# Two-layer transformer backbone with sink attention, differential attention and mixture of experts

A Trainium2 kernel in raw Bass, and a series of changes to it. Each change is traced through the code, then its result is given.

The kernel keeps the residual in `RES` and streams weights in blocks of 2048 words per partition through `WRAW`. ScalarE copies each block to `WHI`, VectorE writes the rest to `WLO`, and TensorE, outside the conditioning rows, multiplies in three terms: high by high, high by low and low by high. The stages are conditioning rows, mixing with sink attention, a gated FFN, differential attention and routed experts, each with norms before or after. Buffers made by `area` share the same SBUF bytes in different phases, and `ps` holds the eight PSUM banks. Hand-written semaphores such as `used`, `hi_done`, `lo_done`, `act_done` and `asp_lo` order the engines.

## The inputs

The reference program's inputs, by name, type and shape:

~~~text
x: float32 [1, 256, 1024]
c: float32 [1, 1024]
ctx: float32 [1, 256, 1024]
c_ctx: float32 [1024]
ada_w: float32 [2, 1024, 6144]
ada_b: float32 [2, 6144]
norm_g: float32 [2, 4, 1024]
mix_in_w: float32 [1, 1024, 1280]
mix_out_w: float32 [1, 1024, 1024]
win_sink: float32 [1, 8]
diff_qkv_w: float32 [1, 1024, 3072]
diff_out_w: float32 [1, 1024, 1024]
diff_lambda: float32 [1, 4, 64]
diff_subln_g: float32 [1, 128]
ffn_in_w: float32 [1, 1024, 5632]
ffn_out_w: float32 [1, 2816, 1024]
router_w: float32 [1, 1024, 8]
expert_in_w: float32 [1, 8, 1024, 7168]
expert_out_w: float32 [1, 8, 3584, 1024]
~~~

## The kernel

This version passes the check below. Parts that the changes do not touch are left out, as marked.

~~~python
from contextlib import ExitStack
import math
import numpy as np
import concourse.bass as bass
from concourse import mybir
F32 = mybir.dt.float32
F32R = mybir.dt.float32r
I32 = mybir.dt.int32
ACT = mybir.ActivationFunctionType
ALU = mybir.AluOpType
AX_X = mybir.AxisListType.X
P = 128
D = 1024
DK = D // P
SEQ = 256
TILES = 4
XT = 2
EPS = 1e-6
NEG = -1e30
HD = 64
FFN = 2816
FG = FFN // 256
NE = 8
ED = 3584
EJ = ED // 512
SCALE = HD ** -0.5
LAM_INIT = 0.8 - 0.6 * math.exp(-0.3)
RAW = 6
SPL = 3
BLK = 2048
ADA_CH = 12
B_ADA0 = 0
B_MIXIN = 8
B_ATT0 = 13
B_MIXOUT = 37
B_FFNIN = 41
B_FFNOUT = B_FFNIN + 2 * FG
B_QKV = B_FFNOUT + FG
B_ATT1 = B_QKV + 12
B_DOUT = B_ATT1 + 16
B_MOE = B_DOUT + 4
IN_BLOCKS = 4 * EJ
OUT_BLOCKS = ED // 256
EB = IN_BLOCKS + OUT_BLOCKS
assert EB % RAW == 0 and EB % SPL == 0
ATT0_CHUNKS = [2, 2, 2, 2, 1, 1, 1, 1]
T_ID, T_TRI, T_ROPE, T_DFT = 0, 128, 384, 576
T_MOE = T_DFT + 1280
T_ALL = T_MOE + 128 * 3 + 16
def constant_tables():
    t = np.zeros((P, T_ALL), np.float64)
    r = np.arange(P)
    t[:, T_ID:T_ID + P] = np.eye(P)
    t[:, T_TRI:T_TRI + P] = np.where(r[None, :] > r[:, None], NEG, 0)
    t[:, T_TRI + P:T_TRI + 2 * P] = np.where(r[None, :] < r[:, None], NEG, 0)
# ... lines 56 to 76 left out
    t[:, T_MOE + 3 * P:] = np.tile(np.arange(8) - 8, 2)[None, :]
    return t.astype(np.float32)
def backbone(nc, x, c, ctx_in, c_ctx, ada_w, ada_b, norm_g, mix_in_w, mix_out_w, win_sink, diff_qkv_w,
             diff_out_w, diff_lambda, diff_subln_g, ffn_in_w, ffn_out_w, router_w, expert_in_w,
             expert_out_w, tables, out):
    stack = ExitStack()
    def sb(name, shape, dt=F32):
        return stack.enter_context(nc.sbuf_tensor(name, shape, dt))
    RES = sb("residual", [P, TILES, D])
    WRAW = sb("w_raw", [P, RAW, BLK])
    WHI = sb("w_hi", [P, SPL, BLK], F32R)
    WLO = sb("w_lo", [P, SPL, BLK], F32R)
    ID = sb("ident", [P, P])
    CST = sb("cond_stationary", [P, DK, P], F32R)
    MROW = sb("mod_rows", [40, 2, P])
    COL = sb("mod_cols", [P, 40])
    ACOL = sb("scale_cols", [P, 2, DK])
    SS = sb("sumsq", [P, 16])
    MS = sb("meansq", [P, 16])
    STD = sb("std", [P, 16])
    Y0 = sb("rstd0", [P, 16])
    Y1 = sb("rstd_tmp", [P, 16])
    RSTD = sb("rstd", [P, 16])
    SINK = sb("sink", [P, 8])
    MX = sb("row_max", [P, 4])
    NEGM = sb("neg_max", [P, 4])
    TS = sb("sink_shifted", [P, 4])
    ES = sb("sink_exp", [P, 4])
    SUMS = sb("row_sums", [P, 4])
    RL = sb("row_recip", [P, 4])
    NRL = sb("row_recip_lam", [P, 4])
    LAM = sb("lam", [P, 4])
    GSUB = sb("subln_col", [P, 2])
    CNT = sb("overflow", [1, 1], I32)
    RW = sb("router", [P, DK, NE])
    LG = sb("logits", [P, 10, XT, NE])
    G9 = sb("gates", [P, XT, NE])
    PA = sb("pos_assign", [P, NE + 1, 2, XT])
    CUR = sb("cur_pa", [P, 2, XT])
    GS = sb("gate_slot", [P, 1])
    def area(*specs):
        with ExitStack() as s:
            return [s.enter_context(nc.sbuf_tensor(n, sh, dt)) for n, sh, dt in specs]
    W0 = 8192
    HT, WORK, MODB, T2 = area(("h_t", [P, 2, DK, 512], F32R), ("work", [P, 12288], F32),
                              ("mod_buf", [P, 1536], F32), ("tables", [P, 512], F32))
    _, ASP = area(("pad_a", [P, W0 + 12288], F32), ("act_split", [P, 2, 2, 512], F32R))
    ZT, P1, PT1 = area(("z_t1", [P, 2, DK, 256], F32R), ("p1", [P, 4, 512], F32), ("pt1", [P, 4, 256], F32))
    (HTE, YS, PTR, YACC, ONEHOT, SIL, TM) = area(
        ("h_te", [P, 2, DK, P], F32R), ("y_split", [P, 2, D], F32R), ("onehot_t", [P, 2 * P], F32R),
        ("y_acc", [P, XT, D], F32), ("onehot", [P, XT, P], F32), ("silu_g", [P, 2, 512], F32),
        ("moe_tables", [P, 400], F32))
    _, ACTT, ACTN, HN = area(("pad_b", [P, W0 + 4096], F32), ("act_t", [P, 2, ED // P, P], F32R),
                             ("act_n", [P, 2, 512], F32), ("h_nat", [P, XT, D], F32))
    _, HTF = area(("pad_c", [P, W0 + 4096], F32), ("h_tf", [P, DK, 256], F32))
    def work(off, *dims):
        n = int(np.prod(dims))
        v = WORK[:, off:off + n]
        if len(dims) == 1:
            return v
        names = "abcd"[:len(dims)]
        return v.rearrange(f"p ({' '.join(names)}) -> p {' '.join(names)}",
                           **{k: d for k, d in zip(names[1:], dims[1:])})
    F_N = work(0, TILES, 512)
    V0 = work(2048, TILES, P)
# ... lines 142 to 145 left out
    DFT = work(9216, 1280)
    AT0 = work(5120, 2, 512)
    K_N = work(6144, TILES, P)
    ROT0 = work(6656, 512)
    QROT = work(10496, 512)
    Q_N = work(7168, TILES, 512)
    ACTF = work(0, FFN // P, 512)
    SILF = work(11264, 2, 512)
# ... lines 154 to 156 left out
    NAT = work(10240, TILES, 512)
    OA = work(10240, XT, D)
    ROT1 = MODB[:, 0:512]
    XN = {0: work(5120, TILES, D), 1: work(0, TILES, D), 2: work(0, TILES, D)}
    TF = {0: work(0, 2, 512), 1: work(4096, 2, 512), 2: work(4096, 2, 512)}
    POST = {0: (work(5120, 2, D), work(7168, D), work(8192, D), work(9216, D)),
# ... lines 163 to 165 left out
    SCB, SHB, NGB = work(0, D), work(1024, D), work(2048, D)
    MR, BI, SH = MODB[0:2, 0:512], MODB[0:2, 512:1024], MODB[0:2, 1024:1536]
    TRI, ROPE = T2[:, 0:256], T2[:, 256:448]
    UPPER, ONES, IOTA, IOTA8 = TM[:, 0:P], TM[:, P:2 * P], TM[:, 2 * P:3 * P], TM[:, 3 * P:3 * P + 16]
    mod = nc.dram_tensor("mod_scratch", [2, 2, 6 * D], F32, kind="Internal").ap()
    ps = stack.enter_context(nc.psum_tensor("ps", [P, 8, 512], F32))
    def sem(name):
        return stack.enter_context(nc.semaphore(name))
# ... lines 174 to 193 left out
    def cols512(w, k0, c0):
        return [(w[k0 * P:(k0 + 4) * P, c0:c0 + 512].rearrange("(k p) n -> p k n", p=P), (4, 512), 0, P)]
    def rows256(w, k0):
        return [(w[k0 * P:(k0 + 2) * P, 0:D].rearrange("(k p) n -> p k n", p=P), (2, D), 0, P)]
    def ada_chunk(q):
        w = ada_w[q // ADA_CH]
        return [cols512(w, 4 * h, 512 * (q % ADA_CH)) for h in range(2)]
# ... lines 201 to 226 left out
    def slot_view(slot, dims, p0, pn):
        v = WRAW[p0:p0 + pn, slot, :]
        if len(dims) == 4:
            return v.rearrange("p (k u n) -> p k u n", k=dims[0], u=2)[:, :, dims[3], :]
        return v.rearrange("p (k n) -> p k n", k=dims[0])
# ... lines 232 to 235 left out
    def moe_base(rnd):
        return B_MOE + NE * EB * rnd
    def moe_landed(rnd, x_, i):
        s = (B_MOE + i) % RAW
        firsts = [j for j in range(EB) if (B_MOE + j) % RAW == s]
        per = sum(16 * moe_parts(j) for j in firsts)
        upto = sum(16 * moe_parts(j) for j in firsts if j <= i)
        return total[s] + rnd * NE * per + x_ * per + upto
    def moe_parts(i):
        return 2 if i < IN_BLOCKS else 1
    ATT0_U = [B_ATT0 + 2 * sum(ATT0_CHUNKS[:g]) for g in range(9)]
    ATT1_U = [B_ATT1 + 2 * g for g in range(9)]
    def ada_end(q):
        if q < 4:
            return 2 * q + 2
        return (B_ATT0 + 2 * (q - 4) if q < 16 else B_ATT1 + 2 * (q - 16)) + 2
# ... lines 252 to 289 left out
    def _(pool):
# ... lines 291 to 293 left out
        def bias(q):
            if q:
                pool.wait_ge(ada_row, q)
            src = ada_b[q // ADA_CH:q // ADA_CH + 1, 512 * (q % ADA_CH):512 * (q % ADA_CH) + 512]
            pool.dma_start(BI, src.broadcast_to([2, 512])).then_inc(bias_in, 16)
        def store(q):
            pool.wait_ge(ada_row, q + 1)
            dst = mod[q // ADA_CH, :, 512 * (q % ADA_CH):512 * (q % ADA_CH) + 512]
            pool.dma_start(dst, MR).then_inc(mod_stored, 16)
        def mod_rows(s):
            layer, piece, gi, need = [(0, 0, 0, 4), (0, 3, 2, 10), (1, 0, 0, 16)][s]
            pool.wait_ge(mod_stored, 16 * need)
            if s == 2:
                pool.wait_ge(cols_tr, 1)
            for st in range(2):
                src = mod[layer, st, piece * D:(piece + 2) * D].rearrange("(k p) -> k p", p=P)
                pool.dma_start(MROW[16 * st:16 * st + 16, s % 2, :], src).then_inc(rows_in[s], 16)
            pool.dma_start(MROW[32:40, s % 2, :], norm_g[layer, gi].rearrange("(k p) -> k p", p=P)).then_inc(rows_in[s], 16)
        def gate_rows(p):
            layer, piece, gi = [(0, 2, 1), (0, 5, 3), (1, 2, 1), (1, 5, 3)][p]
            gb, ngb = POST[p][0], POST[p][1]
            for st in range(gb.shape[1]):
                src = mod[layer, st:st + 1, piece * D:(piece + 1) * D]
                pool.dma_start(gb[:, st, :], src.broadcast_to([P, D])).then_inc(gate_in, 16)
            pool.dma_start(ngb, norm_g[layer, gi:gi + 1, :].broadcast_to([P, D])).then_inc(gate_in, 16)
# ... lines 319 to 322 left out
        pool.dma_start(GSUB[:, 0:1], diff_subln_g.rearrange("a p -> p a")).then_inc(small_in, 16)
        pool.dma_start(RW[:], router_w[0].rearrange("(k p) e -> p k e", p=P)).then_inc(small_in, 16)
        for q in range(4):
            store(q)
# ... lines 327 to 337 left out
        gate_rows(0)
        pool.wait_ge(used, B_FFNOUT + 5)
        gate_rows(1)
        pool.wait_ge(used, B_QKV)
        pool.dma_start(ROPE, tables[:, T_ROPE:T_ROPE + 192]).then_inc(tab_in, 16)
        lam_row = diff_lambda.rearrange("a b d -> a (b d)")
# ... lines 344 to 360 left out
    def _(act):
        at = [0]
        def hi_upto(n):
            for b in range(at[0], min(n, B_MOE)):
                act.wait_ge(landed[b % RAW], land_at[b])
                if b >= SPL:
                    act.wait_ge(used, b - SPL + 1)
                act.activation(WHI[:, b % SPL, :], WRAW[:, b % RAW, :], ACT.Copy).then_inc(hi_done, 1)
            at[0] = max(at[0], n)
        def sqrt(ev, n):
            act.wait_ge(ms_ready, ev + 1)
            act.activation(STD[:, 0:n], MS[:, 0:n], ACT.Sqrt).then_inc(std_ready, 1)
        def shift(q):
            act.wait_ge(used, ada_end(q))
            if q:
                act.wait_ge(ada_row, q)
            act.activation(SH, ps[32:34, 7, :], ACT.Copy).then_inc(ada_shift, 1)
        def norm_hi(s, u):
            for k in range(DK):
                hi_upto(u + SPL)
                act.wait_ge(tf_ready, s * DK + k + 1)
                act.activation(HT[:, 0, k, :], TF[s][:, k % 2, :], ACT.Copy).then_inc(ht_hi, 1)
        def squares(p, tiles, base):
            for t in range(tiles):
                if base + t:
                    act.wait_ge(sq_done, base + t)
                act.activation(POST[p][3].rearrange("p (a b) -> p a b", a=2), ps[:, t::4, :], ACT.Square,
                               accum_out=SS[:, t:t + 1]).then_inc(sq_done, 1)
        act.wait_ge(crow_in, 48)
        act.activation(MROW[0:16, 1, :], MROW[0:16, 0, :], ACT.Silu).then_inc(crow_silu, 1)
        act.wait_ge(cond_tr, 1)
        act.wait_ge(dch, 1)
        act.activation(CST[:, :, 0:2], ps[:, 7, 0:16].rearrange("p (s k) -> p k s", s=2),
                       ACT.Copy).then_inc(cond_hi, 1)
        hi_upto(SPL)
        for q in range(4):
            hi_upto(2 * q + 2 + SPL)
            shift(q)
        sqrt(0, 4)
        norm_hi(0, B_MIXIN)
        hi_upto(B_MIXIN + 2 + SPL)
        act.wait_ge(used, B_MIXIN + 2)
        act.activation(F_N, ps[:, 0:4, :], ACT.Copy).then_inc(f_copied, 1)
        hi_upto(B_MIXIN + 4 + SPL)
        act.wait_ge(used, B_MIXIN + 4)
        for t in range(2, 4):
            ins = act.activation(Q_N[:, t, :].rearrange("p (j g d) -> p g j d", g=2, j=4),
                                 ps[:, 4 + t, :].rearrange("p (g j d) -> p g j d", g=2, j=4), ACT.Copy)
        ins.then_inc(q_ctx, 1)
        hi_upto(B_MIXIN + 5 + SPL)
        act.wait_ge(used, B_MIXIN + 5)
        act.activation(K_N[:, 2:4, :], ps[:, 2:4, 0:P], ACT.Copy)
        act.activation(V0[:, 2:4, :], ps[:, 2:4, P:2 * P], ACT.Copy).then_inc(kv_ctx, 1)
        for n in range(9):
            if n < 8:
                act.wait_ge(dft1, n + 1)
                if n >= 2:
                    act.wait_ge(dft2, n - 1)
                act.activation(AT0[:, n % 2, :], ps[:, 4 + n % 2, :], ACT.Copy).then_inc(at_ready, 1)
            if n >= 1:
                u = n - 1
                act.wait_ge(dft2, u + 1)
                act.activation(HT[:, 0, u % 4, 256 * (u // 4):256 * (u // 4) + 256], ps[:, 6 + u % 2, 0:256],
                               ACT.Copy).then_inc(z_hi, 1)
        act.wait_ge(qk_tr, 1)
        act.activation(KT0, ps[:, 0, :], ACT.Copy).then_inc(qk_evac, 1)
        for j in range(4):
            act.wait_ge(qk_tr, j + 2)
            act.activation(QT0[:, j, :], ps[:, (j + 1) % 4, :], ACT.Copy).then_inc(qk_evac, 1)
        qn = 4
        for g in range(8):
# ... lines 432 to 444 left out
            for c_ in range(0, nk // P, 2):
                act.wait_ge(p_tr, base + c_ + 1)
                act.activation(PT0[:, c_, :], ps[:, 4, :], ACT.Copy).then_inc(pt_even, 1)
            if ATT0_CHUNKS[g] == 2:
                hi_upto(u + 4 + SPL)
# ... lines 450 to 453 left out
            act.activation(HT[HD * kv:HD * kv + HD, 0, 4:8, t * P:t * P + P],
                           ps[HD * kv:HD * kv + HD, 6, :].rearrange("p (j q) -> p j q", j=4),
                           ACT.Copy).then_inc(z_hi, 1)
        hi_upto(B_MIXOUT + SPL)
        hi_upto(B_MIXOUT + 2 + SPL)
        hi_upto(B_FFNIN + SPL)
        act.wait_ge(used, B_FFNIN)
        squares(0, 4, 0)
        sqrt(1, 4)
        sqrt(2, 4)
        norm_hi(1, B_FFNIN)
        for i in range(FG):
            hi_upto(B_FFNIN + 2 * i + 1 + SPL)
            hi_upto(B_FFNIN + 2 * i + 2 + SPL)
            act.wait_ge(used, B_FFNIN + 2 * i + 2)
            if i:
                act.wait_ge(act_done, i)
            b0 = 4 * (i % 2)
            act.activation(SILF, ps[:, b0:b0 + 2, :], ACT.Silu).then_inc(silu_done, 1)
        for k in range(2 * FG):
            act.wait_ge(act_done, k // 2 + 1)
            if k >= 2:
                act.wait_ge(asp_half, k // 2) if k % 2 == 0 else act.wait_ge(used, B_FFNOUT + (k - 1) // 2)
            act.activation(ASP[:, 0, k % 2, :], ACTF[:, k, :], ACT.Copy).then_inc(asp_hi, 1)
            hi_upto(B_FFNOUT + k // 2 + SPL)
        hi_upto(B_QKV + SPL)
        act.wait_ge(used, B_QKV)
        squares(1, 4, 4)
        sqrt(3, 4)
        sqrt(4, 4)
        norm_hi(2, B_QKV)
        def nat_evac_q(n):
            act.wait_ge(nat_tr, n + 1)
            b0 = 4 * (n % 2)
            if n < 2:
                act.activation(QT1[:, 4 * n:4 * n + 4, :],
                               ps[:, b0 + 2:b0 + 4, :].rearrange("p b (j t) -> p (b j) t", j=2),
                               ACT.Copy).then_inc(nat_evac, 1)
            else:
                act.activation(KT1[:, 4 * (n - 2):4 * (n - 2) + 4, :], ps[:, b0:b0 + 4, :],
                               ACT.Copy).then_inc(nat_evac, 1)
        for n in range(6):
            b0 = 4 * (n % 2)
            hi_upto(B_QKV + 2 * n + 1 + SPL)
            hi_upto(B_QKV + 2 * n + 2 + SPL)
            act.wait_ge(used, B_QKV + 2 * n + 2)
            if n in (2, 3):
                act.wait_ge(nat_tr, n)
                act.activation(NAT[:, 2:4, :], ps[:, b0 + 2:b0 + 4, :], ACT.Copy).then_inc(nat_ctx, 1)
            if n >= 4:
                act.activation(V1[:, 0:2, 512 * (n - 4):512 * (n - 4) + 512], ps[:, b0:b0 + 2, :],
                               ACT.Copy).then_inc(v_even, 1)
            if 1 <= n <= 4:
                nat_evac_q(n - 1)
        act.wait_ge(lam_dve, 1)
        act.activation(LAM[:, 2:4], LAM[:, 0:2], ACT.Exp).then_inc(lam_exp, 1)
        for g in range(8):
# ... lines 511 to 523 left out
            act.activation(PT1[:, 0:2, :], ps[:, 4, :].rearrange("p (c q) -> p c q", c=2),
                           ACT.Copy).then_inc(pt_even, 1)
        sqrt(5, 16)
        act.wait_ge(lam_dve, 2)
# ... lines 528 to 531 left out
        hi_upto(B_DOUT + 2 + SPL)
        act.wait_ge(used, B_MOE)
        squares(2, 2, 8)
        sqrt(6, 2)
        sqrt(7, 2)
        act.wait_ge(h_tr, 1)
        act.activation(HTF[:].rearrange("p (b j) t -> p b (j t)", b=4), ps[:, 0:4, :], ACT.Copy).then_inc(h_evac, 1)
        act.wait_ge(d_ready, 1)
        act.activation(LG[:, 9, :, 0:1], LG[:, 9, :, 1:2], ACT.Exp).then_inc(e_ready, 1)
        def experts(rnd):
            base = moe_base(rnd)
            def hte(e):
                act.wait_ge(gather_rdy, 9 * rnd + e + 1)
                act.activation(HTE[:, 0, :, :], ps[:, 2:4, :].rearrange("p b (k s) -> p (b k) s", k=4),
                               ACT.Copy).then_inc(hte_hi, 1)
            def yhi(n, end):
                act.wait_ge(used, end)
                act.wait_ge(gs_done, n)
                act.activation(YS[:, 0, :].rearrange("p (a b) -> p a b", a=2), ps[:, 4:6, :], ACT.Copy,
                               scale=GS[:, 0:1]).then_inc(y_hi, 1)
            hte(0)
            with act.Fori(0, NE) as e:
                J = EJ * NE * rnd + e * EJ
                for i in range(EB):
                    s = (B_MOE + i) % RAW
                    act.wait_ge(landed[s], moe_landed(rnd, e, i))
                    act.wait_ge(used, base + e * EB + (i - SPL + 1))
                    act.activation(WHI[:, (B_MOE + i) % SPL, :], WRAW[:, s, :], ACT.Copy).then_inc(hi_done, 1)
                    if i == 2:
                        yhi(9 * rnd + e + 1, base + e * EB)
                    if i == 15:
                        act.wait_ge(ptt_ready, NE * rnd + e + 1)
                        act.activation(PTR[:], ps[:, 7, 0:2 * P], ACT.Copy).then_inc(pt_done, 1)
                    for j in range(EJ):
                        if i == 4 * j + 6:
                            act.wait_ge(used, base + e * EB + (4 * j + 4))
                            if j >= 2:
                                act.wait_ge(act_done, FG + J + (j - 1))
                            act.activation(SIL[:, j % 2, :], ps[:, 2 * (j % 2), :], ACT.Silu).then_inc(silu_done, 1)
                        if i == 4 * j + 9:
                            act.wait_ge(tr_ready, J + (j + 1))
                            act.activation(ACTT[:, 0, 4 * j:4 * j + 4, :],
                                           ps[:, 6, :].rearrange("p (k s) -> p k s", k=4),
                                           ACT.Copy).then_inc(act_hi, 1)
                    if i == 35:
                        hte(e + 1)
# ... lines 578 to 586 left out
    def _(pe):
        def mm(out_, l, r, first, last):
            return pe.matmul(out_, l, r, start=first, stop=last, skip_group_check=True)
        def split3(outs, lh, ll, whs, wls, first, last):
            for n, o in enumerate(outs):
                mm(o, lh, whs[n], first, False)
                mm(o, lh, wls[n], False, False)
            for n, o in enumerate(outs):
                ins = mm(o, ll, whs[n], False, last)
            return ins
        def ada(q, b):
            if q:
                pe.wait_ge(ada_row, q)
            for h in range(2):
                pe.wait_ge(lo_done, b + h + 1)
                for k in range(4):
                    for w in (WHI, WLO):
                        v = w[:, (b + h) % SPL, :].rearrange("p (k n) -> p k n", k=4)
                        ins = mm(ps[:, 7, :], CST[:, 4 * h + k, :], v[:, k, :], h == 0 and k == 0 and w is WHI,
                                 h == 1 and k == 3 and w is WLO)
                ins.then_inc(used, 1)
        def norm_tr_stage(s):
            pe.wait_ge(xn_ready, 4 * s + 4)
            pe.wait_ge(rows_in[s], 48)
            pe.transpose(ps[:, 0, 0:40], MROW[0:40, s % 2, :], ID[0:40, 0:40]).then_inc(cols_tr, 1)
            for k in range(DK):
                if k >= 4:
                    pe.wait_ge(tf_ready, s * DK + k - 3)
                for t in range(TILES):
                    ins = pe.transpose(ps[:, 4 + k % 4, t * P:(t + 1) * P], XN[s][:, t, k * P:(k + 1) * P], ID[:])
                ins.then_inc(norm_tr, 1)
        def linear(b, src, tiles, banks, halves=2):
            for h in range(halves):
                pe.wait_ge(lo_done, b + h + 1)
                wh = WHI[:, (b + h) % SPL, :].rearrange("p (k n) -> p k n", k=4)
                wl = WLO[:, (b + h) % SPL, :].rearrange("p (k n) -> p k n", k=4)
                for k in range(4):
                    kk = 4 * h + k
                    for t in tiles:
                        ins = split3([ps[:, banks + t, :]], src[:, 0, kk, t * P:(t + 1) * P],
                                     src[:, 1, kk, t * P:(t + 1) * P], [wh[:, k, :]], [wl[:, k, :]],
                                     kk == 0, kk == 7)
                ins.then_inc(used, 1)
        pe.wait_ge(crow_silu, 1)
        pe.transpose(ps[:, 7, 0:16], MROW[0:16, 1, :], ID[0:16, 0:16]).then_inc(cond_tr, 1)
        pe.wait_ge(cond_lo, 1)
        for q in range(4):
            ada(q, 2 * q)
        norm_tr_stage(0)
        pe.wait_ge(ht_lo, DK)
        linear(B_MIXIN, HT, range(4), 0)
        linear(B_MIXIN + 2, HT, range(4), 4)
# ... lines 639 to 643 left out
        for t in range(TILES):
            for k in range(DK):
                ins = split3([ps[:, t, 0:256]], HT[:, 0, k, t * P:(t + 1) * P], HT[:, 1, k, t * P:(t + 1) * P],
                             [wh[:, k, :]], [wl[:, k, :]], k == 0, k == 7)
        ins.then_inc(used, 1)
        pe.wait_ge(tab_in, 48)
        pe.wait_ge(q_x, 1)
# ... lines 651 to 699 left out
        for g in range(8):
# ... lines 701 to 707 left out
            for c_ in range(nk):
                if trs + c_ >= 2:
                    n_before = (trs + c_) // 2
                    pe.wait_ge(pt_even if c_ % 2 == 0 else pt_odd, n_before)
                for j in range(4):
                    ins = pe.transpose(ps[:, 4 + c_ % 2, j * P:(j + 1) * P], PR0[:, j, c_ * P:(c_ + 1) * P], ID[:])
# ... lines 714 to 719 left out
            for c_ in range(nk):
                pe.wait_ge(pt_even if c_ % 2 == 0 else pt_odd, (trs - nk) // 2 + c_ // 2 + 1)
                tk = c_ if g < 4 else c_ + 2
                ins = mm(ps[HD * kv:HD * kv + HD, 6, :], V0[:, tk, HD * kv:HD * kv + HD], PT0[:, c_, :],
# ... lines 724 to 728 left out
        norm_tr_stage(1)
        pe.wait_ge(ht_lo, 2 * DK)
        for i in range(FG):
            if i >= 2:
                pe.wait_ge(act_done, i - 1)
            b0 = 4 * (i % 2)
            for h in range(2):
# ... lines 736 to 739 left out
                for k in range(4):
                    kk = 4 * h + k
                    for u in range(2):
                        for f in range(2):
                            o = ps[:, b0 + 2 * u + f, :]
                            mm(o, wh[:, k, u, f * P:(f + 1) * P], HT[:, 0, kk, :], kk == 0, False)
                            mm(o, wh[:, k, u, f * P:(f + 1) * P], HT[:, 1, kk, :], False, False)
                            ins = mm(o, wl[:, k, u, f * P:(f + 1) * P], HT[:, 0, kk, :], False, kk == 7)
                ins.then_inc(used, 1)
        pe.wait_ge(act_done, FG)
        for m in range(FG):
            b = B_FFNOUT + m
            pe.wait_ge(lo_done, b + 1)
            wh = WHI[:, b % SPL, :].rearrange("p (k n) -> p k n", k=4)
            wl = WLO[:, b % SPL, :].rearrange("p (k n) -> p k n", k=4)
            for k in range(2):
                kk = 2 * m + k
                pe.wait_ge(asp_lo, kk + 1)
                for t in range(TILES):
                    ins = split3([ps[:, t, :], ps[:, 4 + t, :]], ASP[:, 0, k, t * P:(t + 1) * P],
                                 ASP[:, 1, k, t * P:(t + 1) * P], [wh[:, 2 * k + n, :] for n in range(2)],
                                 [wl[:, 2 * k + n, :] for n in range(2)], kk == 0, kk == 2 * FG - 1)
                ins.then_inc(asp_half if k == 0 else used, 1)
        norm_tr_stage(2)
        pe.wait_ge(ht_lo, 3 * DK)
        def nat_transposes(n):
            b0 = 4 * (n % 2)
            if n < 2:
                pe.wait_ge(nat_x, n + 1)
                for j in range(4):
                    for t in range(XT):
                        ins = pe.transpose(ps[:, b0 + 2 + j // 2, (j % 2) * 256 + t * P:(j % 2) * 256 + t * P + P],
                                           NAT[:, t, j * P:(j + 1) * P], ID[:])
            else:
                pe.wait_ge(nat_x, n + 1)
                pe.wait_ge(nat_ctx, n - 1)
                for j in range(4):
                    for t in range(TILES):
                        ins = pe.transpose(ps[:, b0 + j, t * P:(t + 1) * P], NAT[:, t, j * P:(j + 1) * P], ID[:])
            ins.then_inc(nat_tr, 1)
# ... lines 780 to 787 left out
        def scores1(g):
            t, hp = g // 4, g % 4
            if g:
                pe.wait_ge(exps, 8 + g)
            else:
                pe.wait_ge(nat_evac, 4)
            for j in range(4):
                h, p0 = 2 * hp + j // 2, HD * (j % 2)
                ins = mm(ps[:, j, :], QT1[p0:p0 + HD, h, t * P:(t + 1) * P], KT1[p0:p0 + HD, h, :], True, True)
            ins.then_inc(scores, 1)
        scores1(0)
        for g in range(8):
# ... lines 800 to 803 left out
            for hb in range(2):
                if g:
                    pe.wait_ge(pt_even if hb == 0 else pt_odd, 12 + g)
                for cc in range(2):
                    for hh in range(2):
# ... lines 809 to 852 left out
        def experts(rnd):
            base = moe_base(rnd)
            def gather(n):
                pe.wait_ge(onehot_rdy, n)
                for k in range(DK):
                    for t in range(XT):
                        ins = mm(ps[:, 2 + k // 4, (k % 4) * P:(k % 4 + 1) * P], HN[:, t, k * P:(k + 1) * P],
                                 ONEHOT[:, t, :], t == 0, t == XT - 1)
                ins.then_inc(gather_rdy, 1)
            def combine(n, i):
                t, h = i // 2, i % 2
                pe.wait_ge(acc_done, n * 4 + (i + 1))
                for q in range(2):
                    ins = mm(ps[:, 7, :], PTR[:, t * P:(t + 1) * P], YS[:, q, 512 * h:512 * h + 512], q == 0, q == 1)
                ins.then_inc(comb_rdy, 1)
            gather(9 * rnd + 1)
            with pe.Fori(0, NE) as e:
                J = EJ * NE * rnd + e * EJ
# ... lines 871 to 931 left out
    def _(dve):
        at = [0]
        links = [0]
        def link(ins):
            links[0] += 1
            ins.then_inc(dch, 1)
            dve.wait_ge(dch, links[0])
        def lo_upto(n):
            for b in range(at[0], min(n, B_MOE)):
                dve.wait_ge(hi_done, b + 1)
                dve.tensor_tensor(WLO[:, b % SPL, :], WRAW[:, b % RAW, :], WHI[:, b % SPL, :].bitcast(F32),
                                  ALU.subtract).then_inc(lo_done, 1)
            at[0] = max(at[0], n)
        def rstd(ev, n, count, lk=link):
            lk(dve.tensor_scalar(MS[:, 0:n], SS[:, 0:n], 1.0 / count, EPS, ALU.mult, ALU.add))
            dve.sem_inc(ms_ready, 1)
            dve.wait_ge(std_ready, ev + 1)
            lk(dve.reciprocal(Y0[:, 0:n], STD[:, 0:n]))
            lk(dve.tensor_tensor(Y1[:, 0:n], Y0[:, 0:n], Y0[:, 0:n], ALU.mult))
            lk(dve.tensor_tensor(Y1[:, 0:n], Y1[:, 0:n], MS[:, 0:n], ALU.mult))
            lk(dve.tensor_scalar(Y1[:, 0:n], Y1[:, 0:n], -0.5, 1.5, ALU.mult, ALU.add))
            lk(dve.tensor_tensor(RSTD[:, 0:n], Y0[:, 0:n], Y1[:, 0:n], ALU.mult))
        def row(q, b):
            dve.wait_ge(ada_shift, q + 1)
            if q:
                dve.wait_ge(mod_stored, 16 * q)
            dve.wait_ge(bias_in, 16 * (q + 1))
            link(dve.tensor_tensor(MR, ps[0:2, 7, :], SH, ALU.add))
            dve.tensor_tensor(MR, MR, BI, ALU.add).then_inc(ada_row, 1)
        def norm(s, ev, u):
            for t in range(TILES):
                link(dve.tensor_tensor_reduce(XN[s][:, t, :], RES[:, t, :], RES[:, t, :], 1.0, 0.0, ALU.mult,
                                              ALU.add, SS[:, t:t + 1]))
            rstd(ev, 4, D)
            for t in range(TILES):
                dve.tensor_scalar(XN[s][:, t, :], RES[:, t, :], RSTD[:, t:t + 1], None,
                                  ALU.mult).then_inc(xn_ready, 1)
            lo_upto(u + SPL)
            dve.wait_ge(cols_tr, s + 1)
            link(dve.tensor_copy(COL[:], ps[:, 0, 0:40]))
            for st in range(2):
                ins = dve.scalar_tensor_tensor(out=ACOL[:, st, :], in0=COL[:, 16 * st + 8:16 * st + 16], scalar=1.0,
                                               in1=COL[:, 32:40], op0=ALU.add, op1=ALU.mult)
            link(ins)
            def low(k):
                dve.wait_ge(ht_hi, s * DK + k + 1)
                dve.tensor_tensor(HT[:, 1, k, :], TF[s][:, k % 2, :], HT[:, 0, k, :].bitcast(F32),
                                  ALU.subtract).then_inc(ht_lo, 1)
            for k in range(DK):
                dve.wait_ge(norm_tr, s * DK + k + 1)
                if k >= 2:
                    dve.wait_ge(ht_lo, s * DK + k - 1)
                for st in range(2):
                    ins = dve.tensor_scalar(TF[s][:, k % 2, 256 * st:256 * st + 256],
                                            ps[:, 4 + k % 4, 256 * st:256 * st + 256], ACOL[:, st, k:k + 1],
                                            COL[:, 16 * st + k:16 * st + k + 1], ALU.mult, ALU.add)
                ins.then_inc(tf_ready, 1)
                if k:
                    low(k - 1)
            low(DK - 1)
        def post(p, ev, tiles, sq_base, gates):
            gb, ngb, tmp, _ = POST[p]
            dve.wait_ge(gate_in, gates)
            for st in range(gb.shape[1]):
                link(dve.tensor_tensor(gb[:, st, :], gb[:, st, :], ngb, ALU.mult))
            dve.wait_ge(sq_done, sq_base + tiles)
            rstd(ev, tiles, D)
            for t in range(tiles):
                link(dve.scalar_tensor_tensor(out=tmp.rearrange("p (a b) -> p a b", a=2), in0=ps[:, t::4, :],
                                              scalar=RSTD[:, t:t + 1],
                                              in1=gb[:, t // 2, :].rearrange("p (a b) -> p a b", a=2),
                                              op0=ALU.mult, op1=ALU.mult))
                link(dve.tensor_tensor(RES[:, t, :], RES[:, t, :], tmp, ALU.add))
                dve.sem_inc(post_done, 1)
        def rotate(dst, src, tile, heads, rot, end=None):
            d5 = dst.rearrange("p (h a s d) -> p h a s d", a=2, s=2, d=16)
            s5 = src.rearrange("p (h a s d) -> p h a s d", a=2, s=2, d=16)
            r5 = rot.rearrange("p (h a s d) -> p h a s d", a=2, s=2, d=16)
            def tab(kind):
                v = ROPE[:, 64 * kind + 32 * tile:64 * kind + 32 * tile + 32].rearrange("p (a d) -> p a d", a=2)
                return v.unsqueeze(1).broadcast_to([P, heads, 2, 16])
            for s_ in range(2):
                dve.tensor_tensor(d5[:, :, :, s_, :], s5[:, :, :, s_, :], tab(0), ALU.mult)
            dve.tensor_tensor(r5[:, :, :, 0, :], s5[:, :, :, 1, :], tab(2), ALU.mult)
            link(dve.tensor_tensor(r5[:, :, :, 1, :], s5[:, :, :, 0, :], tab(1), ALU.mult))
            if end is None:
                link(dve.tensor_tensor(dst, dst, rot, ALU.add))
            else:
                gjd = "p (g j d) -> p g j d"
                link(dve.tensor_tensor(end.rearrange("p (j g d) -> p g j d", g=2, j=4), dst.rearrange(gjd, g=2, j=4),
                                       rot.rearrange(gjd, g=2, j=4), ALU.add))
        link(dve.memset(CST[:].bitcast(F32), 0.0))
        dve.wait_ge(cond_hi, 1)
        dve.tensor_tensor(CST[:, :, 32:34], ps[:, 7, 0:16].rearrange("p (s k) -> p k s", s=2),
                          CST[:, :, 0:2].bitcast(F32), ALU.subtract).then_inc(cond_lo, 1)
        lo_upto(SPL)
        for q in range(4):
            lo_upto(2 * q + 2 + SPL)
            row(q, 2 * q)
        dve.wait_ge(res_in, 64)
        dve.wait_ge(tab_in, 48)
        norm(0, 0, B_MIXIN)
        lo_upto(B_MIXIN + 4 + SPL)
        dve.wait_ge(used, B_MIXIN + 4)
        for t in range(XT):
            rotate(QROT, ps[:, 4 + t, :], t, 8, ROT0, Q_N[:, t, :])
        dve.sem_inc(q_x, 1)
        lo_upto(B_MIXIN + 5 + SPL)
        dve.wait_ge(used, B_MIXIN + 5)
        for t in range(XT):
            rotate(K_N[:, t, :], ps[:, t, 0:P], t, 2, ROT0[:, 0:P])
        dve.tensor_copy(V0[:, 0:2, :], ps[:, 0:2, P:2 * P]).then_inc(kv_x, 1)
        for u in range(8):
            dve.wait_ge(z_hi, u + 1)
            o = HT[:, 0, u % 4, 256 * (u // 4):256 * (u // 4) + 256]
            dve.tensor_tensor(HT[:, 1, u % 4, 256 * (u // 4):256 * (u // 4) + 256], ps[:, 6 + u % 2, 0:256],
                              o.bitcast(F32), ALU.subtract).then_inc(z_lo, 1)
        link(dve.tensor_scalar(SINK[:], SINK[:], -1.0, None, ALU.mult))
        qn = 4
        trs = 0
        for g in range(8):
# ... lines 1053 to 1058 left out
            link(dve.scalar_tensor_tensor(out=NEGM[:], in0=MX[:], scalar=-SCALE, in1=SINK[:, 4 * kv:4 * kv + 4],
                                          op0=ALU.mult, op1=ALU.min))
            dve.tensor_tensor(TS[:], NEGM[:], SINK[:, 4 * kv:4 * kv + 4], ALU.subtract).then_inc(negmax, 1)
            lo_upto(u + SPL)
            dve.wait_ge(exps, g + 1)
# ... lines 1064 to 1079 left out
            rows, cols = slice(HD * kv, HD * kv + HD), slice(t * P, t * P + P)
            dve.tensor_tensor(HT[rows, 1, 4:8, cols], ps[rows, 6, :].rearrange("p (j q) -> p j q", j=4),
                              HT[rows, 0, 4:8, cols].bitcast(F32), ALU.subtract).then_inc(z_lo, 1)
        lo_upto(B_MIXOUT + SPL)
        lo_upto(B_MIXOUT + 2 + SPL)
        lo_upto(B_FFNIN + SPL)
        post(0, 1, 4, 0, 48)
        norm(1, 2, B_FFNIN)
        for i in range(FG):
            lo_upto(B_FFNIN + 2 * i + 1 + SPL)
            lo_upto(B_FFNIN + 2 * i + 2 + SPL)
            dve.wait_ge(silu_done, i + 1)
            b0 = 4 * (i % 2)
            dve.tensor_tensor(ACTF[:, 2 * i:2 * i + 2, :], SILF, ps[:, b0 + 2:b0 + 4, :],
                              ALU.mult).then_inc(act_done, 1)
        for k in range(2 * FG):
            lo_upto(B_FFNOUT + k // 2 + SPL)
            dve.wait_ge(asp_hi, k + 1)
            dve.wait_ge(act_done, k // 2 + 1)
            dve.tensor_tensor(ASP[:, 1, k % 2, :], ACTF[:, k, :], ASP[:, 0, k % 2, :].bitcast(F32),
                              ALU.subtract).then_inc(asp_lo, 1)
        lo_upto(B_QKV + SPL)
        post(1, 3, 4, 4, 96)
        norm(2, 4, B_QKV)
        dve.wait_ge(tab_in, 64)
        for n in range(6):
            b0 = 4 * (n % 2)
            lo_upto(B_QKV + 2 * n + 1 + SPL)
            lo_upto(B_QKV + 2 * n + 2 + SPL)
            dve.wait_ge(used, B_QKV + 2 * n + 2)
            if n < 4:
                if n:
# ... lines 1112 to 1131 left out
        for g in range(8):
# ... lines 1133 to 1135 left out
            if g:
                dve.wait_ge(exps, 8 + g)
            dve.tensor_scalar(NEGM[:], MX[:], -SCALE, None, ALU.mult).then_inc(negmax, 1)
            lo_upto(u + SPL)
            dve.wait_ge(exps, 8 + g + 1)
# ... lines 1141 to 1169 left out
        for b in range(4):
            dve.wait_ge(z_hi, 16 + b + 1)
            dve.scalar_tensor_tensor(out=ZT[:, 1, 2 * b:2 * b + 2, :],
                                     in0=ps[:, b, :].rearrange("p (h t) -> p h t", h=2), scalar=GSUB[:, 1:2],
                                     in1=ZT[:, 0, 2 * b:2 * b + 2, :].bitcast(F32), op0=ALU.mult,
                                     op1=ALU.subtract).then_inc(z_lo, 1)
        lo_upto(B_DOUT + 2 + SPL)
        post(2, 6, 2, 8, 128)
# ... lines 1178 to 1190 left out
        GT, GA, EB_ = LG[:, 8, :, 0:1], LG[:, 8, :, 1:2], LG[:, 8, :, 2:3]
        EX, DF = LG[:, 9, :, 0:1], LG[:, 9, :, 1:2]
# ... lines 1193 to 1195 left out
        def first_max(lg, m, i_, oh):
            link(dve.tensor_reduce(m, lg, AX_X, ALU.max))
            link(dve.tensor_tensor(EQ, lg, m.broadcast_to(wide), ALU.is_equal))
            link(dve.tensor_tensor(CD, EQ, io8, ALU.mult))
            link(dve.tensor_reduce(i_, CD, AX_X, ALU.min))
            link(dve.tensor_tensor(oh, io8, i_.broadcast_to(wide), ALU.is_equal))
# ... lines 1202 to 1223 left out
        def experts(rnd):
            base = moe_base(rnd)
            n0 = 9 * rnd
            def onehot(src, n):
                dve.tensor_copy(CUR[:], src).then_inc(cur_done, 1)
                dve.wait_ge(cur_done, n)
                for t in range(XT):
                    ins = dve.tensor_scalar(ONEHOT[:, t, :], IOTA, CUR[:, 0, t:t + 1], CUR[:, 1, t:t + 1],
                                            ALU.is_equal, ALU.mult)
                ins.then_inc(onehot_rdy, 1)
            def hte(n):
                dve.wait_ge(hte_hi, n)
                dve.tensor_tensor(HTE[:, 1, :, :], ps[:, 2:4, :].rearrange("p b (k s) -> p (b k) s", k=4),
                                  HTE[:, 0, :, :].bitcast(F32), ALU.subtract).then_inc(hte_lo, 1)
            def ylo(n):
                dve.wait_ge(y_hi, n)
                dve.scalar_tensor_tensor(out=YS[:, 1, :].rearrange("p (a b) -> p a b", a=2), in0=ps[:, 4:6, :],
                                         scalar=GS[:, 0:1],
                                         in1=YS[:, 0, :].bitcast(F32).rearrange("p (a b) -> p a b", a=2),
                                         op0=ALU.mult, op1=ALU.subtract).then_inc(y_lo, 1)
            def accumulate(n, i):
                t, h = i // 2, i % 2
                dve.wait_ge(comb_rdy, n * 4 + (i + 1))
                dve.wait_ge(acc_done, n * 4 + (i + 1))
                o = YACC[:, t, 512 * h:512 * h + 512]
                dve.tensor_tensor(o, o, ps[:, 7, :], ALU.add).then_inc(acc_done, 1)
# ... lines 1250 to 1260 left out
            with dve.Fori(0, NE) as e:
                J = EJ * NE * rnd + e * EJ
# ... lines 1263 to 1302 left out
        def flink(ins):
            fin[0] += 1
            ins.then_inc(fin_chain, 1)
            dve.wait_ge(fin_chain, fin[0])
# ... lines 1307 to 1319 left out
_INS = ["x", "c", "ctx", "c_ctx", "ada_w", "ada_b", "norm_g", "mix_in_w", "mix_out_w", "win_sink", "diff_qkv_w",
        "diff_out_w", "diff_lambda", "diff_subln_g", "ffn_in_w", "ffn_out_w", "router_w", "expert_in_w",
        "expert_out_w"]
_OUTS = [((1, 256, 1024), "float32")]
def kernel(**inputs):
# ... lines 1325 to 1330 left out
    for name in _INS + ["tables"]:
        a = constant_tables() if name == "tables" else _np.ascontiguousarray(inputs[name])
        arrays[f"in_{name}_dram"] = a
        args.append(nc.dram_tensor(f"in_{name}_dram", a.shape, _mybir.dt.from_np(a.dtype), kind="ExternalInput").ap())
    for i, (shape, dtype) in enumerate(_OUTS):
        dt = _mybir.dt.from_np(_np.dtype(dtype))
        args.append(nc.dram_tensor(f"out_{i}_dram", shape, dt, kind="ExternalOutput").ap())
# ... lines 1338 to 1342 left out
~~~

## The check

Each version is built for the chip and then run in the instruction-level simulator with its race detector on. The run must end, and the outputs must be finite and agree with the reference within bounds. A version can fail by a data race (a PSUM bank conflict among them), a semaphore race, a deadlock, NaN or inf, wrong values, a read of memory that it has not written, or a refusal by the build. The simulator fills memory that was never written with NaN and refuses most reads of bytes that still belong to an earlier tile.

## Change 1, to the kernel above

~~~diff
--- before.py
+++ after.py
@@ -746,7 +746,6 @@
                             mm(o, wh[:, k, u, f * P:(f + 1) * P], HT[:, 1, kk, :], False, False)
                             ins = mm(o, wl[:, k, u, f * P:(f + 1) * P], HT[:, 0, kk, :], False, kk == 7)
                 ins.then_inc(used, 1)
-        pe.wait_ge(act_done, FG)
         for m in range(FG):
             b = B_FFNOUT + m
             pe.wait_ge(lo_done, b + 1)
~~~

The change removes TensorE's wait on `act_done` for `FG` ahead of the FFN output matmuls. Two things are to be checked: whether the remaining wait on `asp_lo` holds the first matmul into `ps` until VectorE's last product into `ACTF` has read its banks, and whether ScalarE's last `Silu` read of `ps` is also finished by then.

`FG` is 11. VectorE's product at `i` = 10 has `b0` = 0 and reads `ps[:, 2:4, :]`; the product at `i` = 9 read banks 6 and 7. The low part at `k` = 0, which raises `asp_lo` to 1, stands behind all eleven products on the same queue. The Trainium skill's PSUM page calls VectorE's queue strict FIFO and says that an increment attached to an engine instruction fires on its completion. When `pe.wait_ge(asp_lo, kk + 1)` passes at `kk` = 0, every product has therefore streamed its operands out of `ps`.

ScalarE's last `Silu` reads `ps[:, 0:2, :]` and raises `silu_done` to 11. Product 10 waits for exactly that count, so the chain runs from `Silu` to product 10, to low part 0, to `asp_lo`. The `Silu` on banks 4 and 5 is ordered the same way by count 10.

The first matmuls write `ps[:, t, :]` and `ps[:, 4 + t, :]`, all eight banks, and each is clear. The late parts of `ACTF` keep their guard: ScalarE and VectorE wait `act_done` for 11 at `k` = 20 and 21.

Verdict: it passes the check.

Result: the version passed the check.

## Change 2, to the kernel above

~~~diff
--- before.py
+++ after.py
@@ -1014,12 +1014,7 @@
                 dve.tensor_tensor(d5[:, :, :, s_, :], s5[:, :, :, s_, :], tab(0), ALU.mult)
             dve.tensor_tensor(r5[:, :, :, 0, :], s5[:, :, :, 1, :], tab(2), ALU.mult)
             link(dve.tensor_tensor(r5[:, :, :, 1, :], s5[:, :, :, 0, :], tab(1), ALU.mult))
-            if end is None:
-                link(dve.tensor_tensor(dst, dst, rot, ALU.add))
-            else:
-                gjd = "p (g j d) -> p g j d"
-                link(dve.tensor_tensor(end.rearrange("p (j g d) -> p g j d", g=2, j=4), dst.rearrange(gjd, g=2, j=4),
-                                       rot.rearrange(gjd, g=2, j=4), ALU.add))
+            link(dve.tensor_tensor(dst, dst, rot, ALU.add))
         link(dve.memset(CST[:].bitcast(F32), 0.0))
         dve.wait_ge(cond_hi, 1)
         dve.tensor_tensor(CST[:, :, 32:34], ps[:, 7, 0:16].rearrange("p (s k) -> p k s", s=2),
@@ -1034,7 +1029,7 @@
         lo_upto(B_MIXIN + 4 + SPL)
         dve.wait_ge(used, B_MIXIN + 4)
         for t in range(XT):
-            rotate(QROT, ps[:, 4 + t, :], t, 8, ROT0, Q_N[:, t, :])
+            rotate(Q_N[:, t, :], ps[:, 4 + t, :], t, 8, ROT0)
         dve.sem_inc(q_x, 1)
         lo_upto(B_MIXIN + 5 + SPL)
         dve.wait_ge(used, B_MIXIN + 5)
~~~

The change makes `rotate` always finish with an in-place add and has it write the x queries directly into `Q_N` instead of through `QROT`. Two things are to be checked: whether the head order in `Q_N` for the x tiles is the one the context tiles and later readers use, and whether every write of `Q_N` has landed before `q_x` is raised.

The banks `ps[:, 4 + t, :]` hold the eight query heads in order `(g j d)`. The removed branch stored the sum through `end.rearrange("p (j g d) -> p g j d", g=2, j=4)`, so 64-column slot 2j+g of `Q_N` received head 4g+j. The in-place add leaves head n in slot n. The two agree only where j = 3g, at slots 0 and 7, so six of eight heads are misplaced in tiles 0 and 1. ScalarE still writes tiles 2 and 3 in `(j g d)` order.

Readers treat the tiles alike. `QT0[:, j, :]` takes a whole 512-column bank, four tiles of 128 tokens, and `kv` selects the `V0` columns, the sinks and the rows of `HT`. Slot 1 of an x tile now carries head 1, of group 0, and is handled as head 4, of group 1.

On ordering, the final add of each `rotate` goes through `link`, which waits on its `dch` count before `dve.sem_inc(q_x, 1)`. Both x tiles have landed by then, so nothing races; the attention is finite and belongs to the wrong heads.

Verdict: it gives wrong values.

Result: the version gave wrong values.

~~~text
output 0 (1, 256, 1024): relative error 9.476e-01 (under 2e-2 is asked for); farthest at (0, 157, 571): 10.757635116577148 for -9.90922737121582
~~~

## Change 3, on top of change 1

This one passes the check and is taken as given; later changes start from it.

~~~diff
--- before.py
+++ after.py
@@ -43,6 +43,7 @@
 OUT_BLOCKS = ED // 256
 EB = IN_BLOCKS + OUT_BLOCKS
 assert EB % RAW == 0 and EB % SPL == 0
+ASP_AHEAD = 2
 ATT0_CHUNKS = [2, 2, 2, 2, 1, 1, 1, 1]
 T_ID, T_TRI, T_ROPE, T_DFT = 0, 128, 384, 576
 T_MOE = T_DFT + 1280
@@ -129,6 +130,8 @@
     _, ACTT, ACTN, HN = area(("pad_b", [P, W0 + 4096], F32), ("act_t", [P, 2, ED // P, P], F32R),
                              ("act_n", [P, 2, 512], F32), ("h_nat", [P, XT, D], F32))
     _, HTF = area(("pad_c", [P, W0 + 4096], F32), ("h_tf", [P, DK, 256], F32))
+    def act_split(part, k):
+        return ASP[:, part, k, :] if k < 2 else HT[:, part, (k - 2) % 8, :]
     def work(off, *dims):
         n = int(np.prod(dims))
         v = WORK[:, off:off + n]
@@ -386,6 +389,13 @@
                     act.wait_ge(sq_done, base + t)
                 act.activation(POST[p][3].rearrange("p (a b) -> p a b", a=2), ps[:, t::4, :], ACT.Square,
                                accum_out=SS[:, t:t + 1]).then_inc(sq_done, 1)
+        def act_hi_part(k):
+            act.wait_ge(act_done, k // 2 + 1)
+            if k >= 10:
+                act.wait_ge(used, B_FFNOUT + (k - 8) // 2 + 1)
+            elif k >= 2:
+                act.wait_ge(used, B_FFNOUT)
+            act.activation(act_split(0, k), ACTF[:, k, :], ACT.Copy).then_inc(asp_hi, 1)
         act.wait_ge(crow_in, 48)
         act.activation(MROW[0:16, 1, :], MROW[0:16, 0, :], ACT.Silu).then_inc(crow_silu, 1)
         act.wait_ge(cond_tr, 1)
@@ -463,6 +473,9 @@
         sqrt(2, 4)
         norm_hi(1, B_FFNIN)
         for i in range(FG):
+            if i == FG - 1:
+                act_hi_part(0)
+                act_hi_part(1)
             hi_upto(B_FFNIN + 2 * i + 1 + SPL)
             hi_upto(B_FFNIN + 2 * i + 2 + SPL)
             act.wait_ge(used, B_FFNIN + 2 * i + 2)
@@ -470,12 +483,11 @@
                 act.wait_ge(act_done, i)
             b0 = 4 * (i % 2)
             act.activation(SILF, ps[:, b0:b0 + 2, :], ACT.Silu).then_inc(silu_done, 1)
-        for k in range(2 * FG):
-            act.wait_ge(act_done, k // 2 + 1)
-            if k >= 2:
-                act.wait_ge(asp_half, k // 2) if k % 2 == 0 else act.wait_ge(used, B_FFNOUT + (k - 1) // 2)
-            act.activation(ASP[:, 0, k % 2, :], ACTF[:, k, :], ACT.Copy).then_inc(asp_hi, 1)
-            hi_upto(B_FFNOUT + k // 2 + SPL)
+        for m in range(-ASP_AHEAD, FG):
+            hi_upto(B_FFNOUT + m + SPL)
+            for k in range(2 * (m + ASP_AHEAD), 2 * (m + ASP_AHEAD) + 2):
+                if 2 <= k < 2 * FG:
+                    act_hi_part(k)
         hi_upto(B_QKV + SPL)
         act.wait_ge(used, B_QKV)
         squares(1, 4, 4)
@@ -754,11 +766,14 @@
             for k in range(2):
                 kk = 2 * m + k
                 pe.wait_ge(asp_lo, kk + 1)
-                for t in range(TILES):
-                    ins = split3([ps[:, t, :], ps[:, 4 + t, :]], ASP[:, 0, k, t * P:(t + 1) * P],
-                                 ASP[:, 1, k, t * P:(t + 1) * P], [wh[:, 2 * k + n, :] for n in range(2)],
-                                 [wl[:, 2 * k + n, :] for n in range(2)], kk == 0, kk == 2 * FG - 1)
-                ins.then_inc(asp_half if k == 0 else used, 1)
+                for cols in ((1,), (0,)) if kk == 0 else ((0, 1),):
+                    if cols == (0,):
+                        pe.wait_ge(act_done, FG)
+                    for t in range(TILES):
+                        ins = split3([ps[:, 4 * n + t, :] for n in cols], act_split(0, kk)[:, t * P:(t + 1) * P],
+                                     act_split(1, kk)[:, t * P:(t + 1) * P], [wh[:, 2 * k + n, :] for n in cols],
+                                     [wl[:, 2 * k + n, :] for n in cols], kk == 0, kk == 2 * FG - 1)
+            ins.then_inc(used, 1)
         norm_tr_stage(2)
         pe.wait_ge(ht_lo, 3 * DK)
         def nat_transposes(n):
@@ -988,6 +1003,11 @@
                 if k:
                     low(k - 1)
             low(DK - 1)
+        def act_lo_part(k):
+            dve.wait_ge(asp_hi, k + 1)
+            dve.wait_ge(act_done, k // 2 + 1)
+            dve.tensor_tensor(act_split(1, k), ACTF[:, k, :], act_split(0, k).bitcast(F32),
+                              ALU.subtract).then_inc(asp_lo, 1)
         def post(p, ev, tiles, sq_base, gates):
             gb, ngb, tmp, _ = POST[p]
             dve.wait_ge(gate_in, gates)
~~~

## Change 4, on top of change 3

~~~diff
--- before.py
+++ after.py
@@ -1105,18 +1105,20 @@
         post(0, 1, 4, 0, 48)
         norm(1, 2, B_FFNIN)
         for i in range(FG):
+            if i == FG - 1:
+                act_lo_part(0)
+                act_lo_part(1)
             lo_upto(B_FFNIN + 2 * i + 1 + SPL)
             lo_upto(B_FFNIN + 2 * i + 2 + SPL)
             dve.wait_ge(silu_done, i + 1)
             b0 = 4 * (i % 2)
             dve.tensor_tensor(ACTF[:, 2 * i:2 * i + 2, :], SILF, ps[:, b0 + 2:b0 + 4, :],
                               ALU.mult).then_inc(act_done, 1)
-        for k in range(2 * FG):
-            lo_upto(B_FFNOUT + k // 2 + SPL)
-            dve.wait_ge(asp_hi, k + 1)
-            dve.wait_ge(act_done, k // 2 + 1)
-            dve.tensor_tensor(ASP[:, 1, k % 2, :], ACTF[:, k, :], ASP[:, 0, k % 2, :].bitcast(F32),
-                              ALU.subtract).then_inc(asp_lo, 1)
+        for m in range(-ASP_AHEAD, FG):
+            lo_upto(B_FFNOUT + m + SPL)
+            for k in range(2 * (m + ASP_AHEAD), 2 * (m + ASP_AHEAD) + 2):
+                if 2 <= k < 2 * FG:
+                    act_lo_part(k)
         lo_upto(B_QKV + SPL)
         post(1, 3, 4, 4, 96)
         norm(2, 4, B_QKV)
~~~

The change moves VectorE's low parts onto `act_lo_part`, with the first two issued before the last FFN input product and the rest ahead by `ASP_AHEAD`. Two things are to be checked: whether TensorE's matmuls released by the earlier `asp_lo` write only `ps` banks whose readers are done, and whether the new order of `lo_upto` and `act_lo_part` leaves no circular wait with ScalarE and TensorE.

At `i` = 10 VectorE issues low parts 0 and 1 behind product 9 and ahead of product 10. Product 9 reads banks 6 and 7 and waited `silu_done` for 10, so the `Silu` read of banks 4 and 5 is over too. VectorE's queue is strict FIFO by the Trainium skill's PSUM page, so the first `asp_lo` follows both. At `kk` = 0 TensorE takes `cols` = (1,) first and writes only banks 4 to 7. Banks 0 to 3, still read for `i` = 10, come after `pe.wait_ge(act_done, FG)`, which is product 10's count.

The early parts need only `act_done` 1 and `asp_hi` 1 and 2. TensorE's last input blocks, 61 and 62, were covered by `lo_upto` by `i` = 9, so product 10 is not cut off. From `k` = 2 on the low parts go into `HT`, behind `asp_hi` for k+1; `act_hi_part` has by then waited `used` for 63, past the input matmuls that read `HT`, and from `k` = 10 for the trip that read part k-8.

Afterwards VectorE's trip `m` needs block 65+m and parts 2m+4 and 2m+5 from ScalarE's trip `m`. That trip waits `used` for 63+m (at m = -1 for 63, the last input block), which is TensorE's trip m-1, whose block and parts come from VectorE's trip m-3 or the early work. The index falls each round, so no circle closes.

Verdict: it passes the check.

Result: the version passed the check.
